# A change to a kernel

A Trainium2 kernel in Tile for eight cores. Each change is traced through the code before it is run; then its result is given, and at the end why.

## The inputs

From the reference program:

~~~python
D_MODEL = 1024
BATCH = 1
SEQ = 512
DEPTH = 2
CTX_LEN = 256
GRID_W = 64
D_MIX = D_MODEL
D_S5 = D_MIX // 2
D_LRU = D_MIX - D_S5
S5_GROUP_CH = 16
S5_GROUPS = D_S5 // S5_GROUP_CH
S5_STATE = 64
LRU_HEADS = 8
LRU_HEAD_DIM = D_LRU // LRU_HEADS
LRU_CONV = 4
LRU_PAD = (2, 1)
LRU_C = 8.0
D_FF = 2816
FFN_CONV = 3
N_DIR = 2
N_MOD = 6
LN_EPS = 1e-6
DEEPNORM_ALPHA = (2 * DEPTH) ** 0.25
DEEPNORM_BETA = (8 * DEPTH) ** -0.25
kernel_name = "hybrid_s5_rglru_convffn_deepnorm_dit"
~~~

## The kernel

This version passes the check below. Parts that the changes do not touch are left out, as marked.

~~~python
import math
import numpy as np
import concourse.bass as bass
from concourse import mybir
AF = mybir.ActivationFunctionType
ALU = mybir.AluOpType
f32 = mybir.dt.float32
bf = mybir.dt.bfloat16
i32 = mybir.dt.int32
MUL, ADD, SUB = ALU.mult, ALU.add, ALU.subtract
ALPHA = 4.0 ** 0.25
EPS = 1e-6
TWO_PI = 2.0 * math.pi
G8 = [list(range(8))]
NTX, NTC, NT = 64, 32, 96
# ... lines 16 to 30 left out
def kernel(tc, ins, outs):
    with tc.sbuf_pool(name="const", bufs=1) as cp, tc.sbuf_pool(name="work", bufs=1) as wp, \
            tc.psum_pool(name="ps", bufs=8) as pp:
        Kern(tc, ins, outs, cp, wp, pp).run()
class Kern:
    def __init__(self, tc, ins, outs, cp, wp, pp):
        self.tc, self.nc, self.ins, self.outs = tc, tc.nc, ins, outs
        self.cp, self.wp, self.pp = cp, wp, pp
        self.L = ins["w_in"].shape[0]
    def bank(self, shape, dt=f32, name="pb"):
        return self.pp.tile(shape, dt, name=name, tag="b")
# ... lines 42 to 48 stand in the diff
            (recv,) = cc.sems
            cc.remote_dma_broadcast_einops(out_ap, in_ap, remote_sem=recv, **kw)
            cc.wait_inc(recv, 16, acquire=[out_ap])
    def pump(self, n=10000):
        while n > 0 and self.bg:
            try:
                if next(self.bg[0]) == "tail":
                    return
                n -= 1
            except StopIteration:
                self.bg.pop(0)
    def gate(self, tile_ap, src_ap):
        self.nc.scalar.copy(tile_ap, src_ap)
    def run(self):
        E = mybir.EngineType
        with self.tc.manual_schedule(engines={E.PE, E.Activation, E.DVE, E.Pool}):
            self.body()
    def body(self):
        L = self.L
        self.bg = []
# ... lines 69 to 91 stand in the diff
            self.inproj(l, nt)
            self.mixers(l, last)
            nt2 = NTX if last else NT
            self.glu_out(l, nt2)
            self.close_stage(l, nt2, 2, "up")
            if not last:
# ... lines 98 to 100 left out
            if not last:
# ... lines 102 to 104 left out
    def zeros(self):
        nc, cp = self.nc, self.cp
        self.R1 = cp.tile([128, 8, 9, 32], bf, name="R1")
        self.R2 = cp.tile([128, 8, 9, 32], bf, name="R2")
        self.bp = cp.tile([128, 8, 32], bf, name="bpad")
        self.A1 = cp.tile([128, 4, 8, 32], bf, name="A1p")
        self.XL = cp.tile([128, 774], bf, name="XL")
# ... lines 112 to 122 stand in the diff
        self.nc.vector.tensor_copy(cols[:, 0:n], p[:])
    def load_first(self):
        nc, ins, cp, L = self.nc, self.ins, self.cp, self.L
# ... lines 126 to 133 left out
        ib = cp.tile([128, 256], bf, name="identb")
        self.identb, self.selP = ib[:, 0:128], ib[0:16, 128:256]
        rm = self.rm
        nc.sync.dma_start(out=rm[0:8, :], in_=ins["c"][0].rearrange("(k p) -> k p", p=128))
        nc.sync.dma_start(out=rm[8:16, :], in_=ins["c_ctx"][:].rearrange("(k p) -> k p", p=128))
        nc.scalar.dma_start(out=ib[:], in_=idb[:, :])
        nc.scalar.dma_start(out=rm[16:16 + 6 * L, :], in_=ins["b_mod"][:, :].rearrange("l (k p) -> (l k) p", p=128))
        wm = cp.tile([128, L, 8, 768], bf, name="wmod", tag="big2")
        self.wmod = [wm[:, l] for l in range(L)]
        self.xrow = self.wp.tile([96, 1024], bf, name="xrow", tag="PB", bufs=1)
        nc.sync.dma_start(out=self.xrow[0:64, :], in_=ins["x"][0])
        nc.sync.dma_start(out=self.xrow[64:96, :], in_=ins["ctx"][0])
        self.load_mod(0)
        self.colM = cp.tile([128, 32], f32, name="colM")
        self.rows_to_cols(rm, 32, self.colM)
        self.onesf = cp.tile([128, 96], f32, name="onesf")
        nc.vector.memset(self.onesf[:], 1.0 / 1024.0)
        self.ones_c = cp.tile([128, 1], bf, name="ones_c")
        nc.vector.memset(self.ones_c[:], 1.0 / 1024.0)
        s4 = np.zeros((4, 2, 128), np.float32)
# ... lines 154 to 160 stand in the diff
        nc.vector.memset(self.ones1[:], 1.0)
        self.junk = cp.tile([128, 1], f32, name="junk")
# ... lines 163 to 169 stand in the diff
            self.nc.sync.dma_start(out=self.wmod[l][:, k:k + 4, :], in_=src[:, k:k + 4, :])
    def load_s5(self):
        nc, ins, cp, L = self.nc, self.ins, self.cp, self.L
# ... lines 173 to 181 left out
        swt = nc.inline_tensor(sw.astype(ml_dtypes.bfloat16), name="swap_bf")
        idf = nc.inline_tensor(np.eye(128, dtype=np.float32), name="ident_f")
        self.rs = rs = cp.tile([32, 128], bf, name="rowS")
        for i, nm in enumerate(("s5_lam_re", "s5_lam_im")):
            nc.gpsimd.dma_start(out=rs[8 * L * i:8 * L * (i + 1), :].rearrange("r (h p) -> r h p", h=2),
                                in_=ins[nm][:, :, :, :].rearrange("l d g p -> (l d g) p").unsqueeze(1).to_broadcast([8 * L, 2, 64]))
        self.logdt = cp.tile([1, 8 * L], bf, name="logdt")
        nc.gpsimd.dma_start(out=self.logdt[:], in_=ins["s5_log_dt"][:, :, :].rearrange("l d g -> (l d g)").unsqueeze(0))
        self.crow = cp.tile([128, self.n_row], f32, name="crow")
# ... lines 191 to 199 stand in the diff
        nc.gpsimd.dma_start(out=A[r:r + 4 * L, :].rearrange("r (h p) -> r h p", h=2),
                            in_=ins["lru_conv_w"][:, :, :].rearrange("l j p -> (l j) p").unsqueeze(1).to_broadcast([4 * L, 2, 64]))
        r += 4 * L
        self.acol["cb"] = r
        nc.gpsimd.dma_start(out=A[r:r + L, :].rearrange("r (h p) -> r h p", h=2),
                            in_=ins["lru_conv_b"][:, :].unsqueeze(1).to_broadcast([L, 2, 64]))
        r += L
        for nm in ("lru_b_a", "lru_b_x", "lru_lam"):
            self.acol[nm] = r
            nc.gpsimd.dma_start(out=A[r:r + L, :].rearrange("l (d p) -> l d p", d=2), in_=ins[nm][:, :, :])
            r += L
        self.acol["D"] = r
        src = ins["s5_d"][:, :].rearrange("l (q p) -> (l q) p", q=2)
        nc.gpsimd.dma_start(out=A[r:r + 2 * L, :].rearrange("r (t p) -> r t p", t=4),
# ... lines 214 to 226 stand in the diff
        self.sgn = cp.tile([128, 2], f32, name="sgn")
        nc.vector.memset(self.sgn[0:64, 0:1], -1.0)
        nc.vector.memset(self.sgn[64:128, 0:1], 1.0)
        nc.vector.memset(self.sgn[0:64, 1:2], 1.0)
        nc.vector.memset(self.sgn[64:128, 1:2], -1.0)
# ... lines 232 to 235 left out
    def load_lru(self):
        nc, ins, cp, L = self.nc, self.ins, self.cp, self.L
        self.colA = cp.tile([128, 32], f32, name="colA")
# ... lines 239 to 253 stand in the diff
        for nm in ("ln1_g", "ln1_b", "ln2_g", "ln2_b"):
            nc.sync.dma_start(out=B[r:r + 8 * L, :], in_=ins[nm][:, :].rearrange("l (k p) -> (l k) p", p=128))
            r += 8 * L
        w = ins["ffn_conv_w"]
        self.bcol["fw"] = r
        for m in range(2):
            nc.sync.dma_start(out=B[r + 9 * L * m:r + 9 * L * (m + 1), :],
# ... lines 261 to 263 left out
        nc.sync.dma_start(out=B[r:r + 9 * L, 0:96], in_=w[:, :, :, 256:352].rearrange("l a b p -> (l a b) p"))
        r += 9 * L
        self.bcol["fb"] = r
        for m in range(2):
            nc.sync.dma_start(out=B[r + L * m:r + L * (m + 1), :], in_=ins["ffn_conv_b"][:, 128 * m:128 * m + 128])
        r += 2 * L
        self.bcol["fb2"] = r
        nc.sync.dma_start(out=B[r:r + L, 0:96], in_=ins["ffn_conv_b"][:, 256:352])
        self.colB = cp.tile([128, 128], f32, name="colB")
        self.rowB = B
# ... lines 274 to 278 left out
    def load_win(self, l):
        nc, cp = self.nc, self.cp
        t = cp.tile([128, 8, 256], bf, name="win", tag="win")
        src = self.ins["w_in"][l].rearrange("(k p) n -> p k n", p=128)
        for j, base in enumerate((0, 1024, 512, 512)):
            nc.sync.dma_start(out=t[:, :, 64 * j:64 * j + 64], in_=src[:, :, bass.ds(self.pid * 64 + base, 64)])
        self.win[l] = t
    def load_layer(self, l, gate):
        nc, cp, ins = self.nc, self.cp, self.ins
# ... lines 288 to 300 left out
    def load_up(self, l, gate):
        nc, cp, ins = self.nc, self.cp, self.ins
# ... lines 303 to 306 left out
        for j, base in enumerate((0, 2816)):
            nc.sync.dma_start(out=wu[:, :, 352 * j:352 * j + 352], in_=src[:, :, bass.ds(self.pid * 352 + base, 352)])
        self.wupt = wu
    def load_down(self, l, half, gate):
        nc, cp, ins = self.nc, self.cp, self.ins
        wd = cp.tile([128, 8, 3, 512], bf, name="wdown", tag=f"big{half + 1}")
        if gate is not None:
            self.gate(wd[0:1, 0, :, 0:1], gate.unsqueeze(2).to_broadcast([1, 3, 1]))
        src = ins["ffn_w_down"][l].rearrange("(r f) n -> f r n", f=352)[:, :, 512 * half:512 * half + 512]
        for m in range(3):
            mm = 128 if m < 2 else 96
            nc.sync.dma_start(out=wd[0:mm, :, m, :], in_=src[128 * m:128 * m + mm])
        self.wdown[half] = wd
    def silu(self):
        nc, cp, L = self.nc, self.cp, self.L
        th = cp.tile([128, 16], f32, name="sil_t")
# ... lines 323 to 330 left out
    def mod(self, l):
        nc, cp, L = self.nc, self.cp, self.L
        p = self.bank([128, 6, 2], f32, "pmod")
        for i in range(6):
            for k in range(8):
                nc.tensor.matmul(p[:, i, :], self.wmod[l][:, k, 128 * i:128 * i + 128], self.sil[:, k, :],
                                 start=(k == 0), stop=(k == 7))
        b = 16 + 6 * l
        nc.vector.tensor_tensor(out=self.mods[:, l, :].rearrange("p (i j) -> p i j", j=2), in0=p[:],
                                in1=self.colM[:, b:b + 6].unsqueeze(2).to_broadcast([128, 6, 2]), op=ADD)
        self.exchange(self.MOD[:, l, :].rearrange("p (r f) -> p r f", r=8), self.mods[:, l, :], repeat="R p f -> S p R f")
# ... lines 342 to 344 left out
        nc, cp, L = self.nc, self.cp, self.L
        V, n = nc.vector, 8 * L
# ... lines 347 to 352 left out
        V.tensor_tensor(out=GV[:, :, :, 1], in0=g, in1=g, op=MUL)
        V.scalar_tensor_tensor(out=GV[:, :, :, 2], in0=g, scalar=2.0, in1=GV[:, :, :, 3], op0=MUL, op1=MUL)
        V.tensor_tensor(out=GV[:, :, :, 4], in0=b, in1=b, op=MUL)
# ... lines 356 to 360 left out
        V.tensor_scalar(out=SV[:, :, 0, 1:4], in0=fl(GV[:])[:, :, 0:3], scalar1=1.0 / 1024, scalar2=None, op0=MUL)
        V.scalar_tensor_tensor(out=SV[:, :, 1, 2:4], in0=fl(GV[:])[:, :, 1:3], scalar=1.0 / 1024, in1=SV[:, :, 0, 2:4],
                               op0=MUL, op1=SUB)
# ... lines 364 to 369 left out
        V.tensor_reduce(out=self.KC[:], in_=p[:].rearrange("p n m c -> p n c m"), axis=mybir.AxisListType.X, op=ADD)
        self.AG = cp.tile([128, 2, 2, n], f32, name="AGB")
        V.tensor_scalar(out=self.AG[:], in0=ln, scalar1=ALPHA, scalar2=None, op0=MUL)
    def vectors(self, l, q):
        nc, cp, L = self.nc, self.cp, self.L
        V = nc.vector
# ... lines 376 to 378 left out
        V.tensor_scalar(out=AV[:, :, :, 2], in0=self.modv(l, q + 1), scalar1=1.0, scalar2=None, op0=ADD)
# ... lines 380 to 393 left out
        nc, cp = self.nc, self.cp
# ... lines 395 to 406 left out
    def send(self, parts, nt, rows_fn, first=None, between=None):
        cp, wp = self.cp, self.wp
        self.H = [wp.tile([128, 8, 4, nt], bf, name=f"H{h}", tag=f"H{h}", bufs=1) for h in range(2)]
        self.Rw = wp.tile([16, 8, nt], bf, name="Rw", tag="Rw", bufs=1)
        Hf = [h[:].rearrange("p r k n -> p r (k n)") for h in self.H]
        with self.tc.collective(replica_groups=G8, shared_outs=[Hf[0], Hf[1], self.Rw[:]], sems=3) as cc:
            def rows(rw):
                cc.remote_dma_broadcast_einops(self.Rw[:], rw[:], remote_sem=cc.sems[2], repeat="R p f -> S p R f")
                cc.wait_inc(cc.sems[2], 16, acquire=[self.Rw[:]])
            if first is not None:
                rows(first)
            for h in range(2):
                hs = parts(h)
                cc.remote_dma_broadcast_einops(Hf[h], hs[:].rearrange("p k n -> p (k n)"), remote_sem=cc.sems[h],
                                               repeat="R p f -> S p R f")
                cc.wait_inc(cc.sems[h], 16, acquire=[Hf[h]])
            if first is None:
                rows(rows_fn())
    def token_scales(self, nt):
        self.PB = self.wp.tile([128, 768], f32, name="PB", tag="PB", bufs=1)
        self.rhs_rows = [self.Rw[0:8, :, a:b] for j, a, b in self.segs(nt)]
        for j, a, b in self.segs(nt):
            n = 8 * (b - a)
            p = self.bank([128, n], f32, "pPB")
            self.nc.tensor.matmul(p[:].rearrange("p (r n) -> p r n", r=8), self.selP, self.Rw[:, :, a:b], start=True, stop=True)
            self.nc.scalar.copy(self.PB[:, 512 * j:512 * j + n], p[:])
    def squares(self, t, h, nt):
        nc = self.nc
        s = slice(4 * h, 4 * h + 4)
        nc.scalar.copy(self.tb[:, s, :], t[:, s, 0:nt])
        nc.scalar.activation(self.sq[:, s, :], t[:, s, 0:nt], AF.Square)
    def col1(self, nm, n=1, dt=f32):
        return self.wp.tile([96, n], dt, name=nm, tag="c_" + nm, bufs=1)
    def std(self, D, nt, out, meanwhile=None):
        V = self.nc.vector
        ve, R = self.col1("ve"), self.wp.tile([96, 1], f32, name="rstd", tag="c_rstd", bufs=4)
        V.tensor_scalar(out=ve[0:nt], in0=D, scalar1=0.0, scalar2=EPS, op0=ALU.min, op1=SUB)
# ... lines 444 to 450 left out
        V = nc.vector
# ... lines 452 to 465 left out
    def token_rows(self, nt, ln, between=None, before=None):
        nc = self.nc
        V = nc.vector
# ... lines 469 to 479 left out
        else:
            kc = self.KC[0:nt, ln, :]
            nC, w3, u, E2, nM2, D2 = (self.col1(x, n)[0:nt] for x, n in
# ... lines 483 to 496 left out
            s2 = self.col1("s2")[0:nt]
            R2 = self.std(D2, nt, s2, shifted)
# ... lines 499 to 506 left out
        V.tensor_tensor(out=be[0:nt, 9:10], in0=P, in1=be[0:nt, 8:9], op=SUB)
        if between is not None:
            between()
        pr = self.bank([16, nt], f32, "prow")
        nc.tensor.matmul(pr[:], be[0:nt, :], self.identb[0:nt, 0:nt], start=True, stop=True)
        rw = self.wp.tile([16, nt], bf, name="rows", tag="rows", bufs=1)
        V.tensor_copy(rw[:], pr[:])
        return rw
    def new_squares(self, nt):
        self.tb = self.wp.tile([128, 8, nt], bf, name="tb16", tag="w1", bufs=9)
        self.sq = self.wp.tile([128, 8, nt], bf, name="sq16", tag="sq16", bufs=1)
    def scaled(self, t, h, nt):
        nc = self.nc
        hs = self.wp.tile([128, 4, nt], bf, name="hs", tag="hs", bufs=2)
        s = slice(4 * h, 4 * h + 4)
        for j, a, b in self.segs(nt):
# ... lines 523 to 537 stand in the diff
        nc = self.nc
        s = slice(4 * h, 4 * h + 4)
        G = self.modv(l, gq)
        for j, a, b in self.segs(nt):
            nc.vector.tensor_tensor(out=t[:, s, a:b], in0=self.mix[h][:, :, a:b],
                                    in1=G[:, s, j:j + 1].to_broadcast([128, 4, b - a]), op=MUL)
        nc.vector.tensor_tensor(out=t[:, s, :], in0=t[:, s, :], in1=self.XA[:, s, 0:nt], op=ADD)
    def close_stage(self, l, nt, gq, key):
        nc = self.nc
        V = nc.vector
        n, idx = (0, l) if gq == 2 else (1, self.L + l)
        t = self.tmp([128, 8, nt], f32, "dn")
        self.new_squares(nt)
        self.warm(AF.Sqrt)
        def part(h):
            self.residual(l, nt, gq, h, t)
            hs = self.scaled(t, h, nt)
            self.squares(t, h, nt)
            return hs
        if key == "up":
            before, begin, rest = None, (lambda: self.up_begin(0, nt)), (lambda: self.up_half(1, (0, 1)))
        else:
            before, begin, rest = ((lambda: self.in_half(l + 1, 0, (0,))), (lambda: self.in_half(l + 1, 0, (1, 2, 3))),
                                   (lambda: self.in_half(l + 1, 1)))
        self.send(part, nt, lambda: self.token_rows(nt, idx, begin, before))
        rest()
        M, R = self.M_R
        loc = self.wp.tile([96, 4], bf, name="loc", tag="loc", bufs=1)[0:nt]
        nMR = self.col1("nMR")[0:nt]
        V.scalar_tensor_tensor(out=nMR, in0=M, scalar=-1.0, in1=R, op0=MUL, op1=MUL)
        V.tensor_copy(loc[:, 0:1], R)
        V.tensor_copy(loc[:, 2:3], nMR)
        V.tensor_tensor(out=loc[:, 1:2], in0=R, in1=loc[:, 0:1], op=SUB)
        V.tensor_tensor(out=loc[:, 3:4], in0=nMR, in1=loc[:, 2:3], op=SUB)
        self.token_scales(nt)
# ... lines 573 to 581 stand in the diff
            pl = self.bank([4, nt], f32, "ploc")
            nc.tensor.matmul(pl[:], loc, self.identb[0:nt, 0:nt], start=True, stop=True)
            lr = self.wp.tile([4, nt], bf, name="locr", tag="locr", bufs=1)
            V.tensor_copy(lr[:], pl[:])
            pb = self.bank([128, 2, nt], f32, "pRM")
            for c in range(2):
                nc.tensor.matmul(pb[:, c, :], self.sel4[:, c, :], lr[:], start=True, stop=True)
            rm = self.wp.tile([128, 2, nt], f32, name="rm", tag="rm", bufs=1)
            V.tensor_copy(rm[:], pb[:])
            bc = lambda c: rm[:, c:c + 1, :].to_broadcast([128, 8, nt])
            nc.gpsimd.tensor_tensor(out=t[:], in0=t[:], in1=bc(0), op=MUL)
            nc.gpsimd.tensor_tensor(out=t[:], in0=t[:], in1=bc(1), op=ADD)
        def affine():
            for k in range(8):
                o = 8 * l + k
                V.tensor_scalar(out=XA[:, k, :], in0=t[:, k, :], scalar1=self.AG[:, n, 0, o:o + 1],
                                scalar2=self.AG[:, n, 1, o:o + 1], op0=MUL, op1=ADD)
        self.broadcast = broadcast
        self.affine = affine
    def reduce_angle(self, x, n, cp, name, two=False):
        nc = self.nc
        ni = self.tmp([128, n], i32, name + "i") if n > 100 else cp.tile([128, n], i32, name=name + "i", tag=f"ri{n}", bufs=1)
        nc.vector.tensor_scalar(out=ni[:], in0=x, scalar1=1.0 / TWO_PI, scalar2=None, op0=MUL)
        c1 = float(np.float32(6.28125)) if two else float(np.float32(TWO_PI))
        c2 = TWO_PI - 6.28125
        r = self.tmp([128, n], f32, name + "r") if n > 100 else cp.tile([128, n], f32, name=name + "r", tag=f"rr{n}", bufs=2)
        nc.vector.scalar_tensor_tensor(out=r[:], in0=ni[:], scalar=-c1, in1=x, op0=MUL, op1=ADD)
        if two:
            nc.vector.scalar_tensor_tensor(out=r[:], in0=ni[:], scalar=-c2, in1=r[:], op0=MUL, op1=ADD)
        pi = float(np.nextafter(np.float32(math.pi), np.float32(0)))
        nc.vector.tensor_scalar(out=r[:], in0=r[:], scalar1=pi, scalar2=-pi, op0=ALU.min, op1=ALU.max)
        return r
    def sincos(self, r, n, s_out, c_out, name):
        nc = self.nc
        a = self.tmp([128, n], f32, name + "a")
        nc.scalar.activation(s_out, r[:], AF.Sin)
        nc.scalar.activation(a[:], r[:], AF.Abs)
        nc.scalar.activation(c_out, a[:], AF.Sin, scale=-1.0, bias=self.halfpi[:])
    def s5_common(self):
        nc, cp, wp, L = self.nc, self.cp, self.wp, self.L
        n = 8 * L
        lr = self.colS[:, 0:n]
        li = self.colS[:, n:2 * n]
        p = self.bank([128, n], f32, "pdt")
        nc.tensor.matmul(p[:], self.ones1[:], self.logdt[:], start=True, stop=True)
        T = lambda nm: cp.tile([128, n], f32, name="s5" + nm)
        V, TT = nc.vector, nc.vector.tensor_tensor
        dt, rho, th = T("dt"), T("rho"), T("th")
        nc.scalar.activation(dt[:], p[:], AF.Exp)
        TT(out=rho[:], in0=lr, in1=dt[:], op=MUL)
# ... lines 632 to 662 stand in the diff
        phr = self.reduce_angle(ph8[:], n, wp, "ph")
# ... lines 664 to 708 stand in the diff
        self.c1 = cp.tile([128, n, 16], f32, name="c1t")
        self.c2 = cp.tile([128, n, 16], f32, name="c2t")
        yield
        yield from self.s5_layer(0)
    def s5_layer(self, l):
        nc = self.nc
        V, TT = nc.vector, nc.vector.tensor_tensor
        o = slice(8 * l, 8 * l + 8)
        B1 = self.B1[:, o, :]
        pB2 = self.bank([128, 8, 16], f32, "pB2")
        nc.tensor.matmul(pB2[:].rearrange("p a b -> p (a b)"), self.swap[:], B1.rearrange("p a b -> p (a b)"), start=True, stop=True)
        bR, bI, bRs, bIs = (t[:, o].unsqueeze(2).to_broadcast([128, 8, 16]) for t in self.beta_cols)
        u, u2 = self.tmp([128, 8, 16], f32, "ub"), self.tmp([128, 8, 16], f32, "ub2")
        b1, b2 = self.b1[:, o, :], self.b2[:, o, :]
        TT(out=b1, in0=B1, in1=bR, op=MUL)
        TT(out=u[:], in0=pB2[:], in1=bIs, op=MUL)
        TT(out=b2, in0=pB2[:], in1=bRs, op=MUL)
        TT(out=u2[:], in0=B1, in1=bI, op=MUL)
        TT(out=b1, in0=b1, in1=u[:], op=ADD)
        TT(out=b2, in0=b2, in1=u2[:], op=SUB)
        yield
        for v, dst in ((0, self.c1), (1, self.c2)):
            pc = self.bank([128, 128], f32, "pc")
            for i in range(2):
                nc.tensor.matmul(pc[64 * i:64 * i + 64, :], self.crows[:, l, i if v == 0 else 1 - i, :], self.identb[:],
                                 start=True, stop=True, skip_group_check=True)
            sc = self.sgn[:, 1:2] if v == 0 else -1.0
            nc.scalar.activation(dst[:, o, :].rearrange("p a b -> p (a b)"), pc[:], AF.Copy if v else AF.Identity, scale=sc)
        yield
    def s5_prep(self, l):
        nc, cp, wp = self.nc, self.cp, self.wp
        o = 8 * l
        R1, R2, bp = self.R1, self.R2, self.bp
        def grp(t3, g2):
            return t3.rearrange("p (a b) c -> p a b c", b=2)[:, :, g2]
        def cmul(eng, dst, a, n, ne, eo, g2, x, y, op):
# ... lines 745 to 752 stand in the diff
            return lambda: eng.tensor_tensor(out=out, in0=ta[:], in1=tb[:], op=op)
        def series(todo):
# ... lines 755 to 765 stand in the diff
        SIN = cp.tile([128, 2, 4, 97], f32, name="SIN", tag="SIN")
        A8 = cp.tile([128, 2, 4, 97], f32, name="A8", tag="A8")
        ang = self.tmp([128, 776], f32, "angk")
        def angles():
            for d in range(2):
                oo = o + 4 * d
                nc.vector.tensor_tensor(out=ang[:, 388 * d:388 * d + 388].rearrange("p (g q) -> p g q", g=4),
                                        in0=self.phi[:, oo:oo + 4].unsqueeze(2).to_broadcast([128, 4, 97]),
                                        in1=self.kidx[:, d, :].unsqueeze(1).to_broadcast([128, 4, 97]), op=MUL)
                nc.gpsimd.tensor_copy(A8[:, d], self.r8[:, oo:oo + 4].unsqueeze(2).to_broadcast([128, 4, 97]))
                yield
            nc.gpsimd.memset(A8[:, 0, :, 0:1], 0.0)
            nc.gpsimd.memset(A8[:, 1, :, 96:97], 0.0)
            r = self.reduce_angle(ang[:], 776, wp, "rk")
            yield
            fl = lambda t: t[:].rearrange("p d g q -> p (d g q)")
            self.sincos(r, 776, fl(SIN), fl(COS), "rk")
            yield
        LS1 = cp.tile([128, 8, 2, 128], bf, name="LS1", tag="LS1")
        LS2 = cp.tile([128, 8, 2, 128], bf, name="LS2", tag="LS2")
        A1 = self.A1
# ... lines 787 to 800 left out
        TO = cp.tile([128, 2, 2, 256], bf, name="TO", tag="TO")
        self.s5 = dict(LS1=LS1, LS2=LS2, R1=R1, R2=R2, TO=TO, COS=COS, SIN=SIN, A8=A8)
        def response(pr_):
            p = self.bank([128, 2, 256], f32, "pto")
            for tau in range(8):
                hp, t4 = tau // 4, tau % 4
                first = True
                for d in range(2):
                    for g2 in range(2):
# ... lines 810 to 816 left out
                        nc.tensor.matmul(out, bp[:, dg, :], rhs.rearrange("p a b -> p (a b)"),
                                         start=(first and hp == 0), stop=True, skip_group_check=True)
                        first = False
            D = self.acol["D"] + 2 * l + pr_
            for hp in range(2):
                for h in range(2):
                    src = p[:, hp, 128 * h:128 * h + 128]
                    dst = TO[:, pr_, hp, 128 * h:128 * h + 128]
                    if h == hp:
                        nc.vector.scalar_tensor_tensor(out=dst, in0=self.identf[:], scalar=self.colA[:, D:D + 1],
                                                       in1=src, op0=MUL, op1=ADD)
                    else:
                        nc.scalar.copy(dst, src)
        def blocks():
            for g2 in range(2):
                nc.vector.tensor_copy(grp(bp[:], g2)[:, :, 16 * g2:16 * g2 + 16], grp(self.b1[:, o:o + 8, :], g2))
        if l == 0:
            for _ in r_products(nc.gpsimd, R2, self.c2, self.c1, SUB):
                pass
            yield from a_products(0)
            state_weights(0)
# ... lines 838 to 847 stand in the diff
            blocks()
            yield from r_products(nc.vector, R1, self.c1, self.c2, ADD)
            yield from r_products(nc.vector, R2, self.c2, self.c1, SUB)
            yield from a_products(0)
            yield "tail"
            state_weights(0)
            yield from a_products(1)
# ... lines 855 to 857 left out
            yield from angles()
    def lru_common(self):
        nc, cp, L = self.nc, self.cp, self.L
        self.rows_to_cols(self.rowL, 32, self.colA)
        a = self.acol
        lam = self.colA[:, a["lru_lam"]:a["lru_lam"] + L]
        T = lambda nm: cp.tile([128, L], f32, name="lru" + nm)
        na, e, ln, rl, sp = T("na"), T("e"), T("ln"), T("rl"), T("sp")
        nc.vector.scalar_tensor_tensor(out=na[:], in0=lam, scalar=-1.0, in1=lam, op0=MUL, op1=ALU.min)
        nc.scalar.activation(e[:], na[:], AF.Exp)
        nc.scalar.activation(ln[:], e[:], AF.Ln, bias=self.one_c[:])
        nc.vector.tensor_scalar(out=rl[:], in0=lam, scalar1=-1.0, scalar2=0.0, op0=MUL, op1=ALU.max)
        nc.vector.tensor_tensor(out=sp[:], in0=rl[:], in1=ln[:], op=ADD)
        self.sp4, self.sm4, self.hba, self.hbx = T("sp4"), T("sm4"), T("hba"), T("hbx")
        nc.vector.tensor_scalar(out=self.sp4[:], in0=sp[:], scalar1=4.0, scalar2=None, op0=MUL)
        nc.vector.tensor_scalar(out=self.sm4[:], in0=sp[:], scalar1=-4.0, scalar2=None, op0=MUL)
        for dst, nm in ((self.hba, "lru_b_a"), (self.hbx, "lru_b_x")):
            nc.vector.tensor_scalar(out=dst[:], in0=self.colA[:, a[nm]:a[nm] + L], scalar1=0.5, scalar2=None, op0=MUL)
# ... lines 876 to 883 stand in the diff
        self.fb = []
        for m in range(3):
            for t in range(9):
                c = b["fw"] + 9 * L * m + l * 9 + t if m < 2 else b["fw2"] + l * 9 + t
                nc.vector.tensor_scalar(out=self.fd[:, t, m, :], in0=self.identb[:], scalar1=self.colB[:, c:c + 1],
# ... lines 889 to 891 left out
    def x_in(self):
        nc = self.nc
        p = self.bank([128, 8, 96], bf, "pxt")
        for k in range(8):
            nc.tensor.transpose(p[:, k, :], self.xrow[:, 128 * k:128 * k + 128], self.identb[0:96, 0:96])
        self.x0 = self.tmp([128, 8, 96], bf, "x0")
        nc.vector.tensor_copy(self.x0[:], p[:])
        self.XA = self.wp.tile([128, 8, 96], f32, name="XA", tag="XA", bufs=2)
        def affine():
            nc.gpsimd.tensor_scalar(out=self.XA[:], in0=self.x0[:], scalar1=ALPHA, scalar2=None, op0=MUL)
        self.affine, self.broadcast = affine, None
    def in_half(self, l, h, pieces=(0, 1, 2, 3)):
        nc, W = self.nc, self.win[l]
        if h == 0 and 0 in pieces:
            self.pin = [[self.bank([128, 512], f32, f"px{m}"), self.bank([128, 256], f32, f"pc{m}")] for m in range(2)]
        for i, (m, (j, a, b)) in enumerate((m, seg) for m in (1, 0) for seg in self.segs(NT)):
            if i in pieces:
                o = self.pin[m][j][:].rearrange("p (r n) -> p r n", r=8)
                for k in range(4):
                    nc.tensor.matmul(o, W[:, 4 * h + k, 128 * m:128 * m + 128], self.H[h][:, :, k, a:b],
                                     start=(h == 0 and k == 0), stop=False, skip_group_check=True)
# ... lines 913 to 921 stand in the diff
                nc.tensor.matmul(ps[m][j][:].rearrange("p (r n) -> p r n", r=8), wj[:, 128 * m:128 * m + 128], self.rhs_rows[j],
                                 start=False, stop=True, skip_group_check=True)
        XL, PB = self.XL, self.PB
        self.ug = self.tmp([128, 768], bf, "ug")
        V = nc.vector
        self.warm(AF.Exp)
        V.tensor_tensor(out=XL[:, 261:773], in0=ps[1][0][:], in1=PB[:, 0:512], op=MUL)
        V.tensor_tensor(out=XL[:, 2:258], in0=ps[1][1][:], in1=PB[:, 512:768], op=MUL)
        V.tensor_tensor(out=self.ug[:, 256:768], in0=ps[0][0][:], in1=PB[:, 0:512], op=MUL)
        V.tensor_tensor(out=self.ug[:, 0:256], in0=ps[0][1][:], in1=PB[:, 512:768], op=MUL)
        if l + 1 < self.L:
            self.load_win(l + 1)
# ... lines 934 to 940 stand in the diff
        pxc = self.bank([128, 512], f32, "xcx")
        pcc = self.bank([128, 256], f32, "xcc")
        for p, a, n in ((pxc, 259, 512), (pcc, 0, 256)):
            for j in range(4):
                PE.matmul(p[:], self.cdiag[:, 4 * l + j, :], XL[:, a + j:a + j + n], start=(j == 0), stop=(j == 3))
        U = self.wp.tile([128, 2, 192], bf, name="U", tag="U")
# ... lines 947 to 949 left out
        XC = tmp([128, 768], bf, "XC")
        cb = self.colA[:, self.acol["cb"] + l:self.acol["cb"] + l + 1]
        for p, a, b in ((pxc, 256, 768), (pcc, 0, 256)):
            ACT.activation(XC[0:64, a:b], p[0:64, :], AF.Identity, bias=cb[0:64])
            ACT.activation(XC[64:128, a:b][:, ::-1], p[64:128, :], AF.Identity, bias=cb[64:128])
        mz = self.wp.tile([128, 3, 4, 97], f32, name="mz", tag="mz", bufs=1)
        Z = [mz[:, 0], mz[:, 1]]
        IX = [mz[:, 2], tmp([128, 4, 97], f32, "IX1", tag="IX1", bufs=1)[:]]
        G.memset(Z[0][:, :, 0:1], 0.0)
        G.memset(Z[1][:, :, 96:97], 0.0)
        CG = tmp([128, 2, 4, 97], bf, "CG")
        SG = tmp([128, 2, 4, 97], bf, "SG")
        def states(d):
            ps = []
            for v, LS in ((0, s5["LS1"]), (1, s5["LS2"])):
                p = self.bank([128, 4, 96], f32, f"s{v}")
                for g in range(4):
                    segs = ((0, 192, 0),) if d == 0 else ((64, 192, 0), (0, 64, 64))
                    for a, b, o in segs:
                        n = (b - a) // 2
                        for h in range(2):
                            PE.matmul(p[:, g, o:o + n], LS[:, d * 4 + g, h, :], U[:, g // 2, a + h:b:2],
# ... lines 972 to 974 left out
            z2 = tmp([128, 4, 96], f32, "z2", tag="w1", bufs=9)
            V.tensor_tensor(out=Z[d][:, :, zs], in0=ps[0][:], in1=COS[:, d, :, zs], op=MUL)
            V.tensor_tensor(out=z2[:], in0=ps[1][:], in1=SIN[:, d, :, zs], op=MUL)
            G.tensor_tensor(out=Z[d][:, :, zs], in0=Z[d][:, :, zs], in1=z2[:], op=ADD)
        def gates(Wt, dst, hb):
            for a, n in ((256, 512), (0, 256)):
                pg = self.bank([128, n], f32, "pg")
                PE.matmul(pg[:], Wt[:, l, :], XC[:, a:a + n], start=True, stop=True)
# ... lines 983 to 993 stand in the diff
        ACT.activation(av[:], thr[:], AF.Exp, scale=sm, bias=sm)
        ACT.activation(a2[:], av[:], AF.Square)
        ACT.activation(tq[:], thr[:], AF.Tanh, scale=sp, bias=sp)
        V.scalar_tensor_tensor(out=thi[:], in0=thi[:], scalar=1.0, in1=XC[:], op0=ADD, op1=MUL)
        fl = lambda t: t.rearrange("p g q -> p (g q)")
        V.tensor_tensor_scan(fl(IX[0]), fl(A8[:, 0]), fl(Z[0]), 0.0, MUL, ADD)
        G.tensor_tensor(out=CG[:, 0], in0=IX[0], in1=COS[:, 0], op=MUL)
        V.tensor_tensor(out=SG[:, 0], in0=IX[0], in1=SIN[:, 0], op=MUL)
        V.tensor_tensor_scan(fl(IX[1])[:, ::-1], fl(A8[:, 1])[:, ::-1], fl(Z[1])[:, ::-1], 0.0, MUL, ADD)
        G.tensor_tensor(out=CG[:, 1], in0=IX[1], in1=COS[:, 1], op=MUL)
        V.scalar_tensor_tensor(out=a2[:], in0=a2[:], scalar=1.0, in1=tq[:], op0=ADD, op1=MUL)
        V.tensor_tensor(out=SG[:, 1], in0=IX[1], in1=SIN[:, 1], op=MUL)
        self.pump()
        if self.broadcast is not None:
            self.broadcast()
        ACT.activation(tq[:], a2[:], AF.Sqrt, scale=0.25)
# ... lines 1010 to 1016 stand in the diff
        HS = tmp([128, 768], bf, "HS")
        V.tensor_tensor_scan(HS[:], av[:], thi[:], 0.0, MUL, ADD)
        py = self.bank([128, 2, 2, 96], f32, "py")
        for pr in range(2):
            for h in range(2):
# ... lines 1022 to 1024 left out
                for d in range(2):
                    for R, X in ((s5["R2"], SG), (s5["R1"], CG)):
# ... lines 1027 to 1035 left out
                for i, (w, x, a, b) in enumerate(mm):
                    PE.matmul(py[:, pr, h, a:b], w, x, start=(i == 0), stop=(i == len(mm) - 1), skip_group_check=True)
# ... lines 1038 to 1044 left out
        nt = NTX if last else NT
# ... lines 1046 to 1050 left out
        V.tensor_tensor(out=Y[64:128, :, 0:NTX], in0=hv(HL, 256, 768), in1=hv(gg, 256, 768), op=MUL)
# ... lines 1052 to 1065 left out
    def glu_out(self, l, nt):
        nc = self.nc
        Yr = self.Yr
        th = self.tmp([64, 8, nt], bf, "thg")
# ... lines 1070 to 1116 left out
    def ffn(self, l, nt):
# ... lines 1118 to 1121 left out
        PB, V = self.PB, nc.vector
# ... lines 1123 to 1168 left out
        self.ar = self.wp.tile([128, 8, 3 * 96], bf, name="actr", tag="actr")
# ... lines 1170 to 1175 left out
    def down(self, l, nt):
        nc = self.nc
        A = self.ar[:].rearrange("p r (m n) -> p r m n", m=3)
# ... lines 1179 to 1191 left out
        nc, l, nt = self.nc, self.L - 1, NTX
        V = nc.vector
        rows = self.cp.tile([64, 2, 1024], bf, name="gbrow", tag="wup")
        for i, nm in enumerate(("ln2_g", "ln2_b")):
# ... lines 1196 to 1210 left out
        V.scalar_tensor_tensor(out=D[:, 0:1], in0=S[:, 0:1], scalar=S[:, 0:1], in1=S[:, 4:5], op0=MUL, op1=SUB)
# ... lines 1212 to 1214 left out
        V.scalar_tensor_tensor(out=nMR, in0=S[:, 0:1], scalar=-1.0, in1=R, op0=MUL, op1=MUL)
# ... lines 1216 to 1230 left out
~~~

## The check

Each version is built for the chip and then run in the instruction-level simulator with its race detector on. The run must end, and the outputs must be finite and agree with the reference within bounds. A version can fail by a data race, a semaphore race, a deadlock, NaN or inf, wrong values, a read of memory that it has not written, or a refusal by the build. The simulator fills memory that was never written with NaN and refuses most reads of bytes that still belong to an earlier tile. Tile gives a tile its slot at its first write; tiles of one tag take their slots in the order in which the code first writes them, while other ready work may be reordered; a deadlock over slots is found when the kernel is built. The race detector takes semaphore waits and drains, with what follows from them, as order. Queue order serves between TensorE's matmuls and transposes, except in the row-tile case below; on another engine it does not order a compute instruction's write after an earlier compute instruction's read, whatever the distance. It also counts as data races, when nothing orders them, two engines on one PSUM bank and 32-partition quadrant, reads included; two matmuls from different row tiles of one tiling mode into one bank and quadrant; and two Pool instructions in which different Q7 cores both read or both write the same 16 partitions, the cores being counted from each operand's start partition. A wait on an engine's compute instruction covers its earlier compute instructions. Most reads of SBUF or PSUM bytes last written under another tensor's name are refused, padding included.

## Change 1, to the kernel above

~~~diff
--- before.py
+++ after.py
@@ -42,7 +42,7 @@
     def tmp(self, shape, dt=f32, name="tmp", tag=None, bufs=None):
         if tag is None:
             n = int(np.prod(shape[1:]))
-            tag, bufs = ("w3", 5) if dt in (f32, i32) else ("w1", 9)
+            tag, bufs = ("w3", 4) if dt in (f32, i32) and n > 384 else ("w1", 9)
         return self.wp.tile(shape, dt, name=name, tag=tag, bufs=bufs)
     def exchange(self, out_ap, in_ap, **kw):
         with self.tc.collective(replica_groups=G8, shared_outs=[out_ap], sems=1) as cc:
@@ -69,23 +69,35 @@
         self.zeros()
         self.load_first()
         self.load_s5()
+        self.load_win(0)
         self.load_lru()
         self.silu()
+        nc = self.nc
+        nc.gpsimd.memset(self.R2[:], 0.0)
+        nc.gpsimd.memset(self.R1[:], 0.0)
         self.rows_to_cols(self.rs, 16 * L, self.colS)
         self.bg = [self.s5_common(), self.s5_prep(0)]
+        self.pump(3)
+        self.x_in()
+        self.pump(4)
+        self.mod(0)
+        nc.gpsimd.memset(self.XL[:], 0.0)
         self.pump(2)
-        self.x_in()
-        self.pump(2)
-        rw = self.open_rows(NT)
-        self.pump(2)
-        self.mod(0)
-        self.pump(1)
+        self.new_squares(NT)
+        for h in range(2):
+            self.squares(self.x0, h, NT)
         self.vectors(0, 0)
-        self.open_stage(NT, rw)
+        self.open_stage(NT)
         self.pump()
         self.corrections("in", 0)
+        self.token_scales(NT)
         self.load_late()
         self.lru_common()
+        nc.gpsimd.memset(self.up[:], 0.0)
+        nc.gpsimd.memset(self.upc[:], 0.0)
+        self.in_half(0, 0)
+        self.in_half(0, 1)
+        self.pump()
         nt = NT
         for l in range(L):
             last = l == L - 1
@@ -112,11 +124,9 @@
         self.up = cp.tile([128, 3, 10, 66], bf, name="upad")
         self.upc = cp.tile([128, 3, 258], bf, name="upadc")
         self.rm = cp.tile([32, 128], bf, name="rowM")
-        nc.vector.memset(self.rm[:], 0.0)
-        for t in (self.A1[:].rearrange("p a b c -> p (a b c)"), self.R1[:].rearrange("p a b c -> p (a b c)"),
-                  self.R2[:].rearrange("p a b c -> p (a b c)"), self.bp[:].rearrange("p a b -> p (a b)"), self.XL[:],
-                  self.up[:].rearrange("p a b c -> p (a b c)"), self.upc[:].rearrange("p a b -> p (a b)")):
-            nc.vector.memset(t.bitcast(f32), 0.0)
+        self.rowL = cp.tile([32, 128], bf, name="rowL")
+        for t in (self.rm, self.rowL, self.A1, self.bp):
+            nc.vector.memset(t[:], 0.0)
     def rows_to_cols(self, rows, n, cols):
         p = self.bank([128, n], bf, "ptr")
         self.nc.tensor.transpose(p[:], rows[0:n, :], self.identb[0:n, 0:n])
@@ -154,7 +164,7 @@
         s4[0:2, 0], s4[2:4, 1] = 1.0, 1.0
         s4t = nc.inline_tensor(s4.reshape(4, 256).astype(b16), name="sel4_bf")
         self.sel4 = cp.tile([4, 2, 128], bf, name="sel4")
-        nc.sync.dma_start(out=self.sel4[:].rearrange("p a b -> p (a b)"), in_=s4t[:, :])
+        self.s4t = s4t
         self.beta = cp.tile([96, 16], bf, name="beta")
         nc.vector.memset(self.beta[:], 0.0)
         self.ones1 = cp.tile([1, 128], bf, name="ones1")
@@ -163,7 +173,6 @@
         self.half1 = cp.tile([1, 96], bf, name="half1")
         nc.vector.memset(self.half1[:], 0.5)
         self.win, self.wup, self.wdown = {}, {}, {}
-        self.load_win(0)
     def load_mod(self, l):
         src = self.ins["w_mod"][l].rearrange("(k p) n -> p k n", p=128)
         for k in range(0, 8, 4):
@@ -191,9 +200,7 @@
         nc.gpsimd.dma_start(out=self.crow[:], in_=cr[0, :].partition_broadcast(128))
         self.kidx = self.crow[:, 0:194].rearrange("p (d q) -> p d q", d=2)
         self.eidx = self.crow[:, 194:228].rearrange("p (d q) -> p d q", d=2)
-        A = cp.tile([32, 128], bf, name="rowL")
-        nc.vector.memset(A[:], 0.0)
-        self.rowL = A
+        A = self.rowL
         self.acol = {}
         r = 0
         self.acol["cw"] = r
@@ -214,13 +221,13 @@
                             in_=src.unsqueeze(1).to_broadcast([2 * L, 4, 32]))
         r += 2 * L
         self.swap = cp.tile([128, 128], bf, name="swap")
-        nc.gpsimd.dma_start(out=self.swap[:], in_=swt[:, :])
+        nc.sync.dma_start(out=self.swap[:], in_=swt[:, :])
         self.B1 = cp.tile([128, 8 * L, 16], bf, name="B1")
         for i, nm in enumerate(("s5_b_re", "s5_b_im")):
-            nc.gpsimd.dma_start(out=self.B1[64 * i:64 * i + 64], in_=ins[nm][:, :, :, :, :].rearrange("l d g p c -> p (l d g) c"))
+            nc.sync.dma_start(out=self.B1[64 * i:64 * i + 64], in_=ins[nm][:, :, :, :, :].rearrange("l d g p c -> p (l d g) c"))
         self.crows = cp.tile([128, L, 2, 64], bf, name="crows")
         for i, nm in enumerate(("s5_c_re", "s5_c_im")):
-            nc.gpsimd.dma_start(out=self.crows[:, :, i, :], in_=ins[nm][:, :, :, :, :].rearrange("l d g c p -> (d g c) l p"))
+            nc.sync.dma_start(out=self.crows[:, :, i, :], in_=ins[nm][:, :, :, :, :].rearrange("l d g c p -> (d g c) l p"))
         self.identf = cp.tile([128, 128], f32, name="identf")
         nc.gpsimd.dma_start(out=self.identf[:], in_=idf[:, :])
         self.colS = cp.tile([128, 32], f32, name="colS")
@@ -239,15 +246,16 @@
         self.WA = cp.tile([128, L, 128], bf, name="WA")
         self.WX = cp.tile([128, L, 128], bf, name="WX")
         for t, nm in ((self.WA, "lru_w_a"), (self.WX, "lru_w_x")):
-            nc.vector.memset(t[:], 0.0)
+            nc.gpsimd.memset(t[:], 0.0)
             for d in range(2):
                 nc.sync.dma_start(out=t[64 * d:64 * d + 64, :, 64 * d:64 * d + 64],
                                   in_=ins[nm][:, d, 0, :, :].rearrange("l i j -> i l j"))
     def load_late(self):
         nc, ins, cp, L = self.nc, self.ins, self.cp, self.L
         gate = self.PB[0:1, 0:1]
+        nc.sync.dma_start(out=self.sel4[:].rearrange("p a b -> p (a b)"), in_=self.s4t[:, :])
         B = cp.tile([128, 128], bf, name="rowB")
-        nc.gpsimd.memset(B[:], 0.0)
+        nc.vector.memset(B[:], 0.0)
         self.gate(B[0:1, 0:1], gate)
         r = 0
         self.bcol = {"ln": 0}
@@ -523,15 +531,8 @@
             nc.vector.tensor_tensor(out=hs[:, :, a:b], in0=t[:, s, a:b],
                                     in1=self.Af[:, s, j:j + 1].to_broadcast([128, 4, b - a]), op=MUL)
         return hs
-    def open_rows(self, nt):
-        self.new_squares(nt)
-        for h in range(2):
-            self.squares(self.x0, h, nt)
-        return self.token_rows(nt, None)
-    def open_stage(self, nt, rw):
-        self.send(lambda h: self.scaled(self.x0, h, nt), nt, None, first=rw)
-        self.token_scales(nt)
-        self.in_begin = None
+    def open_stage(self, nt):
+        self.send(lambda h: self.scaled(self.x0, h, nt), nt, lambda: self.token_rows(nt, None))
     def warm(self, func):
         self.nc.scalar.activation(self.junk[:], self.one_c[:], func)
     def residual(self, l, nt, gq, h, t):
@@ -573,9 +574,9 @@
         gate = self.PB[0:1, 0:1]
         if key == "up":
             self.load_down(l, 0, gate)
+            self.load_down(l, 1, gate)
         else:
             self.load_layer(l + 1, gate)
-            self.load_down(l + 1, 1, gate)
         XA = self.wp.tile([128, 8, nt], f32, name="XA", tag="XA", bufs=2)
         self.XA = XA
         def broadcast():
@@ -632,31 +633,38 @@
         TT(out=th[:], in0=li, in1=dt[:], op=MUL)
         yield
         E1, Th, em1 = T("E1"), T("Th"), T("em1")
-        nc.scalar.activation(E1[:], rho[:], AF.Exp)
-        nc.scalar.activation(Th[:], rho[:], AF.Tanh, scale=0.5)
-        V.scalar_tensor_tensor(out=em1[:], in0=E1[:], scalar=1.0, in1=Th[:], op0=ADD, op1=MUL)
-        yield
-        self.rho = rho
-        thr = self.reduce_angle(th[:], n, wp, "tha", two=True)
-        self.thr = T("thr")
-        V.tensor_copy(self.thr[:], thr[:])
-        yield
         self.PR = cp.tile([128, n, 17], f32, name="PR")
         self.PI = cp.tile([128, n, 17], f32, name="PI")
         mag = self.tmp([128, n * 17], f32, "mag")
         ang = self.tmp([128, n * 17], f32, "ang")
         rm = self.tmp([128, n * 17], f32, "rm")
-        for l in range(L):
-            for d in range(2):
-                o = (l * 2 + d) * 4
-                ex = self.eidx[:, d, :].unsqueeze(1).to_broadcast([128, 4, 17])
-                TT(out=ang[:, o * 17:(o + 4) * 17].rearrange("p (g e) -> p g e", g=4),
-                   in0=self.thr[:, o:o + 4].unsqueeze(2).to_broadcast([128, 4, 17]), in1=ex, op=MUL)
-                TT(out=rm[:, o * 17:(o + 4) * 17].rearrange("p (g e) -> p g e", g=4),
-                   in0=rho[:, o:o + 4].unsqueeze(2).to_broadcast([128, 4, 17]), in1=ex, op=MUL)
+        def powers(dst, base):
+            TT(out=dst[:].rearrange("p (l d g e) -> p l d g e", l=L, d=2, g=4)[:, :, d],
+               in0=base[:].rearrange("p (l d g) -> p l d g", l=L, d=2)[:, :, d].unsqueeze(3).to_broadcast([128, L, 4, 17]),
+               in1=self.eidx[:, d, :].unsqueeze(1).unsqueeze(1).to_broadcast([128, L, 4, 17]), op=MUL)
+        self.rho = rho
+        nc.scalar.activation(E1[:], rho[:], AF.Exp)
+        nc.scalar.activation(Th[:], rho[:], AF.Tanh, scale=0.5)
+        for d in range(2):
+            powers(rm, rho)
         nc.scalar.activation(mag[:], rm[:], AF.Exp)
         self.r8 = T("r8")
         nc.scalar.activation(self.r8[:], rho[:], AF.Exp, scale=8.0)
+        yield
+        thr = self.reduce_angle(th[:], n, wp, "tha", two=True)
+        self.thr = T("thr")
+        V.tensor_copy(self.thr[:], thr[:])
+        s2, sth = T("s2"), T("sth")
+        nc.scalar.activation(s2[:], self.thr[:], AF.Sin, scale=0.5)
+        nc.scalar.activation(sth[:], self.thr[:], AF.Sin)
+        V.scalar_tensor_tensor(out=em1[:], in0=E1[:], scalar=1.0, in1=Th[:], op0=ADD, op1=MUL)
+        yield
+        for d in range(2):
+            powers(ang, self.thr)
+        ar = self.reduce_angle(ang[:], n * 17, wp, "an")
+        sn = self.tmp([128, n * 17], f32, "sn17")
+        cs = self.tmp([128, n * 17], f32, "cs17")
+        self.sincos(ar, n * 17, sn[:], cs[:], "an")
         yield
         ph8 = T("ph8")
         V.tensor_scalar(out=ph8[:], in0=self.thr[:], scalar1=8.0, scalar2=None, op0=MUL)
@@ -664,45 +672,34 @@
         self.phi = T("phi")
         V.tensor_copy(self.phi[:], phr[:])
         yield
-        ar = self.reduce_angle(ang[:], n * 17, wp, "an")
+        q, a_r, a_i = T("q"), T("a_r"), T("a_i")
+        m2, m3 = T("m2"), T("m3")
+        TT(out=q[:], in0=s2[:], in1=s2[:], op=MUL)
+        TT(out=m2[:], in0=lr, in1=lr, op=MUL)
+        TT(out=m3[:], in0=li, in1=li, op=MUL)
+        TT(out=q[:], in0=q[:], in1=E1[:], op=MUL)
+        TT(out=m2[:], in0=m2[:], in1=m3[:], op=ADD)
+        TT(out=a_i[:], in0=E1[:], in1=sth[:], op=MUL)
+        V.scalar_tensor_tensor(out=a_r[:], in0=q[:], scalar=-2.0, in1=em1[:], op0=MUL, op1=ADD)
+        rec = T("rec")
+        V.reciprocal(rec[:], m2[:])
         yield
-        s2, sth = T("s2"), T("sth")
-        nc.scalar.activation(s2[:], self.thr[:], AF.Sin, scale=0.5)
-        nc.scalar.activation(sth[:], self.thr[:], AF.Sin)
-        sn = self.tmp([128, n * 17], f32, "sn17")
-        cs = self.tmp([128, n * 17], f32, "cs17")
-        self.sincos(ar, n * 17, sn[:], cs[:], "an")
+        bR, bI, t1, t2 = T("bR"), T("bI"), T("t1"), T("t2")
+        sg = self.sgn[:, 0:1]
+        bIs, bRs = T("bIs"), T("bRs")
+        TT(out=bR[:], in0=a_r[:], in1=lr, op=MUL)
+        TT(out=t1[:], in0=a_i[:], in1=li, op=MUL)
+        TT(out=bI[:], in0=a_i[:], in1=lr, op=MUL)
+        TT(out=t2[:], in0=a_r[:], in1=li, op=MUL)
+        TT(out=bR[:], in0=bR[:], in1=t1[:], op=ADD)
+        TT(out=bI[:], in0=bI[:], in1=t2[:], op=SUB)
+        TT(out=bR[:], in0=bR[:], in1=rec[:], op=MUL)
+        TT(out=bI[:], in0=bI[:], in1=rec[:], op=MUL)
+        V.tensor_scalar(out=bRs[:], in0=bR[:], scalar1=sg, scalar2=None, op0=MUL)
+        V.tensor_scalar(out=bIs[:], in0=bI[:], scalar1=sg, scalar2=None, op0=MUL)
         flat = lambda t: t[:].rearrange("p a b -> p (a b)")
         TT(out=flat(self.PR), in0=mag[:], in1=cs[:], op=MUL)
         TT(out=flat(self.PI), in0=mag[:], in1=sn[:], op=MUL)
-        yield
-        q, a_r, a_i = T("q"), T("a_r"), T("a_i")
-        TT(out=q[:], in0=s2[:], in1=s2[:], op=MUL)
-        TT(out=q[:], in0=q[:], in1=E1[:], op=MUL)
-        V.scalar_tensor_tensor(out=a_r[:], in0=q[:], scalar=-2.0, in1=em1[:], op0=MUL, op1=ADD)
-        yield
-        TT(out=a_i[:], in0=E1[:], in1=sth[:], op=MUL)
-        m2, m3 = T("m2"), T("m3")
-        TT(out=m2[:], in0=lr, in1=lr, op=MUL)
-        TT(out=m3[:], in0=li, in1=li, op=MUL)
-        TT(out=m2[:], in0=m2[:], in1=m3[:], op=ADD)
-        rec = T("rec")
-        V.reciprocal(rec[:], m2[:])
-        yield
-        bR, bI, t1 = T("bR"), T("bI"), T("t1")
-        TT(out=bR[:], in0=a_r[:], in1=lr, op=MUL)
-        TT(out=t1[:], in0=a_i[:], in1=li, op=MUL)
-        TT(out=bR[:], in0=bR[:], in1=t1[:], op=ADD)
-        TT(out=bR[:], in0=bR[:], in1=rec[:], op=MUL)
-        TT(out=bI[:], in0=a_i[:], in1=lr, op=MUL)
-        TT(out=t1[:], in0=a_r[:], in1=li, op=MUL)
-        TT(out=bI[:], in0=bI[:], in1=t1[:], op=SUB)
-        TT(out=bI[:], in0=bI[:], in1=rec[:], op=MUL)
-        yield
-        sg = self.sgn[:, 0:1]
-        bIs, bRs = T("bIs"), T("bRs")
-        V.tensor_scalar(out=bIs[:], in0=bI[:], scalar1=sg, scalar2=None, op0=MUL)
-        V.tensor_scalar(out=bRs[:], in0=bR[:], scalar1=sg, scalar2=None, op0=MUL)
         self.beta_cols = bR, bI, bRs, bIs
         self.b1 = cp.tile([128, n, 16], f32, name="b1t")
         self.b2 = cp.tile([128, n, 16], f32, name="b2t")
@@ -745,8 +742,9 @@
             pick = lambda t: grp(t[:, o + a:o + a + n], g2)
             P = lambda t: pick(t)[:, :, eo:eo + ne].unsqueeze(3).to_broadcast([128, n // 2, ne, 16])
             Q = lambda t: pick(t).unsqueeze(2).to_broadcast([128, n // 2, ne, 16])
-            ta = self.tmp([128, n // 2, ne, 16], f32, "ta", tag="w1", bufs=9)
-            tb = self.tmp([128, n // 2, ne, 16], f32, "tb", tag="w1", bufs=9)
+            tag, bufs = ("cm", 2) if eng is nc.gpsimd else ("w1", 9)
+            ta = self.tmp([128, n // 2, ne, 16], f32, "ta", tag=tag, bufs=bufs)
+            tb = self.tmp([128, n // 2, ne, 16], f32, "tb", tag=tag, bufs=bufs)
             eng.tensor_tensor(out=ta[:], in0=P(self.PR), in1=Q(x), op=MUL)
             eng.tensor_tensor(out=tb[:], in0=P(self.PI), in1=Q(y), op=MUL)
             out = dst.rearrange("p (a b) e c -> p a b e c", b=2)[:, :, g2, :, 16 * g2:16 * g2 + 16]
@@ -755,11 +753,15 @@
             last = None
             for args in todo:
                 add = cmul(*args)
+                if args[0] is nc.gpsimd:
+                    add()
+                    add = None
                 if last is not None:
                     last()
                 last = add
                 yield
-            last()
+            if last is not None:
+                last()
         def r_products(eng, R, x, y, op):
             return series([(eng, R[:, a:a + 4], a, 4, 9, 8, g2, x, y, op) for g2 in range(2) for a in (0, 4)])
         COS = cp.tile([128, 2, 4, 97], f32, name="COS", tag="COS")
@@ -838,10 +840,10 @@
             yield from angles()
             yield from a_products(1)
             state_weights(1)
+            blocks()
+            for _ in r_products(nc.gpsimd, R1, self.c1, self.c2, ADD):
+                pass
             yield "tail"
-            blocks()
-            yield from r_products(nc.vector, R1, self.c1, self.c2, ADD)
-            yield
             response(0)
             response(1)
         else:
@@ -876,8 +878,7 @@
         self.cdiag = cp.tile([128, 4 * L, 128], bf, name="cdiag")
         for q in range(4 * L):
             c = a["cw"] + q
-            nc.vector.tensor_scalar(out=self.cdiag[:, q, :], in0=self.identb[:], scalar1=self.colA[:, c:c + 1],
-                                    scalar2=None, op0=MUL)
+            nc.scalar.activation(self.cdiag[:, q, :], self.identb[:], AF.Identity, scale=self.colA[:, c:c + 1])
     def ffn_prep(self, l):
         nc, cp, b, L = self.nc, self.cp, self.bcol, self.L
         self.fd = cp.tile([128, 9, 3, 128], bf, name="fdiag", tag="fdiag")
@@ -913,9 +914,6 @@
     def inproj(self, l, nt):
         nc = self.nc
         wj = self.wj
-        if l == 0:
-            self.in_half(l, 0)
-            self.in_half(l, 1)
         ps = self.pin
         for m in (1, 0):
             for j, a, b in self.segs(NT):
@@ -934,7 +932,7 @@
     def mixers(self, l, last):
         nc = self.nc
         ug, XL = self.ug, self.XL
-        V, ACT, G, PE = nc.vector, nc.scalar, nc.gpsimd, nc.tensor
+        V, ACT, G, PE = nc.vector, nc.scalar, nc.gpsimd if l else nc.vector, nc.tensor
         s5 = self.s5
         COS, SIN, A8 = s5["COS"], s5["SIN"], s5["A8"]
         tmp = self.tmp
@@ -983,11 +981,9 @@
                 ACT.activation(dst[:, a:a + n], pg[:], AF.Tanh, scale=0.5, bias=hb[:, l:l + 1])
         thr, thi = tmp([128, 768], f32, "thr"), tmp([128, 768], bf, "thi")
         states(0)
-        self.pump(2)
         gates(self.WA, thr, self.hba)
         gates(self.WX, thi, self.hbx)
         states(1)
-        self.pump(2)
         av, tq = tmp([128, 768], f32, "av"), tmp([128, 768], bf, "tq")
         a2 = tmp([128, 768], bf, "a2")
         sp, sm = self.sp4[:, l:l + 1], self.sm4[:, l:l + 1]
@@ -1010,7 +1006,6 @@
         if l == 0:
             for k in range(1, self.L):
                 self.mod(k)
-                self.load_down(0, 1, None)
             self.ln_consts()
         self.vectors(l, 3)
         V.tensor_tensor(out=thi[:], in0=thi[:], in1=tq[:], op=MUL)
~~~

### Trace

1. Hunks in order.
 - `tmp`: float tiles of at most 384 elements move from "w3" to "w1"; "w3" drops from 5 to 4 slots.
 - `body`: `load_win(0)`, `mod(0)`, `x_in`, squares and the first `in_half` pair move; R1, R2, XL, up and upc are zeroed on Pool.
 - `zeros`: only rm, rowL, A1 and bp stay on Vector.
 - `load_first`, `load_late`: the `sel4` load moves; B is zeroed on Vector.
 - `load_s5`: swap, B1 and crows load from SP.
 - `load_lru`: WA and WX are zeroed on Pool.
 - `open_stage`: rows are now sent after the halves.
 - `close_stage`: both `load_down` calls sit under "up".
 - `s5_common`: reordered, with `powers` and new tile `t2`.
 - `cmul`, `series`: Pool gets tag "cm" with 2 slots and adds at once.
 - `s5_prep(0)`: R1 moves to Pool before "tail".
 - `lru_common`: cdiag moves to ScalarE.
 - `inproj`, `mixers`: `in_half`, two `pump(2)` calls and a `load_down` go; G is Vector for l = 0.

2. Does "w1" overflow its slot size? 384 floats take 1536 bytes; `CG` of 776 bf16 already takes 1552. `powers` tiles hold 16·17 = 272 floats, 1088 bytes. The slot size does not grow.

3. Can nine "w1" slots deadlock at the start? First writes run `rm`, `mag` (pump(3)), `x0`, then in pump(4) `ang`, `ani`, `anr`, `sn`, the Abs tile, `cs`: nine tiles. The tenth is `ub` in `s5_layer`. By then `rm` ended at `nc.scalar.activation(mag[:], rm[:], AF.Exp)`, `ang` at the reduction, and `mag`, `cs`, `sn` at the PR and PI products, all issued earlier and none waiting on `ub`. Only `x0` is long-lived, then `tb16` joins. Vector `cmul` pairs hold at most four more.

4. Can four "w3" slots deadlock? In `angles` the order is `angk`, `rki`, `rkr`, `rka`; `angk` and `rki` are finished by the scalar_tensor_tensor and hold back nothing. With one live `dn` the count before `rka` is four, and two are free once `rkr` is written. In `mixers`, `thr`, `av` and a live `dn` make three. Lines 1070 to 1168 are left out, so any float tiles there cannot be counted.

5. Does pumping finish things in order? `s5_common` yields seven times, `s5_layer(0)` twice. pump(3) ends after em1, pump(4) after c1/c2 are declared, pump(2) after c1/c2 are written. The next `pump()` pops that generator and runs `s5_prep(0)` to "tail". Then `lru_common` fills colA, and the last `pump()` runs `response(0)` and `response(1)`, which read `self.colA[:, D:D + 1]`. colA is written before it is read, and TO is complete before `mixers`.

6. Do the removed `pump(2)` calls leave layer 1 short? `states(0)` reads LS1 and COS before the first removed pump, so those needed earlier completion already. The remaining `self.pump()` precedes the `py` matmuls that use R1, R2 and TO. For layer 0 the list is empty by then.

7. `powers`: dst viewed as [p, l, d, g, e] and indexed at d gives [128, 2, 4, 17]. base gives [128, 2, 4] plus a broadcast 17; eidx gives [128, 17] broadcast over l and g. Three free dims match `cmul`'s operands. Offset (l·2+d)·4·17 equals the old loop's. The arithmetic after it is the old formulas: `t2` only replaces the reused `t1`, and bI still subtracts a_r·li.

8. Does `cm` with two slots hang? `ta` and `tb` take both; `add()` runs at once in `series`, so the next `ta` waits only on an earlier Pool instruction. The old delayed add would have needed four slots; the branch `if args[0] is nc.gpsimd` prevents that. With the last item on Pool, `last` is None and the new guard skips it. `cmul` operands span all 128 partitions from 0, so each Q7 core touches its own 16. Operands are PR, PI, c1, c2, R1 and R2, with the temporaries `ta` and `tb`, all SBUF, and the Trainium skill bars Pool only from PSUM.

9. First writes. R1 and R2 are zeroed on Pool before any product. bp and A1 are zeroed in `zeros`. rowL is zeroed whole there before the DMA rows. XL is zeroed before `inproj` writes 2:258 and 261:773, leaving the pads zero. up and upc are zeroed before the layer loop, and no earlier printed line uses them. `sel4` is first read in `broadcast`, which is None until `close_stage`, later than `load_late`.

10. `load_late` reads PB at `gate`; `token_scales(NT)` now precedes it. PB shares its single slot with `xrow`, last read by the `x_in` transposes, issued earlier. `corrections` now runs before `token_scales`; its lines 395 to 406 are left out, so a PB or `rhs_rows` read there cannot be excluded. `in_begin` has no printed reader.

11. Opening send: `vectors` comes after `mod(0)`, so `scaled` has its coefficients. `squares` fill tb and sq before `token_rows(nt, None)`. Rows follow the halves through `if first is None: rows(rows_fn())`, the form that `close_stage` uses, with separate semaphores 0, 1 and 2.

12. PSUM: `pin` holds four banks from `in_half(0, 0)` to the products in `inproj`. The two response tiles add two, making six of eight. win is loaded before `corrections` and `in_half`. Each (m, j) group has its own bank and starts once at h = 0, k = 0, so another group's flag clear cannot reach it.

13. `load_down(l, 1, gate)`: "big2" holds wmod until `mod(1)` in the layer-0 `mixers`, and `close_stage(..., "up")` follows. In layer 1 the slot's last reader is `down(0)`, already issued. Both halves are set before `down`. The gate broadcast [1, 3, 1] suits either half.

14. Engines. cdiag's ScalarE form uses a [128, 1] float scale, allowed by the Trainium skill's ScalarE page; Identity with a pointer scale also appears in `s5_layer`. G as Vector may do the printed memsets and tensor_tensor ops, whose inputs share a start partition. The skill's DMA page allows casts only from GpSimd. `swap` loads a bf16 inline tensor into bf16. B1 and crows are bf16 tiles; other inputs, x and lru_w_a among them, already load to bf16 tiles from SP, which points to bf16 inputs, though the s5_b and s5_c dtype is not printed.

15. Space: "w3" gives back one slot of 3104 bytes. "cm" adds about 2·1152 for the printed products, and `t2` adds 64. The sum shrinks by some 700 bytes unless the left-out a_products tiles are larger.

16. No fault follows from the printed lines. The riskiest new access is `response` reading colA from the moved pump, closed by `self.lru_common()` standing before the last `self.pump()`. The remaining doubt is slot pressure in the left-out ffn lines and the left-out body of `corrections`. The forecast is a pass.

Verdict before the run: it passes the check (chance of passing: 78 in 100).

### Result

The version passed the check.

## Why change 1 passed

A near version read memory that it had not written, or went out of bounds:

~~~text
concourse.bass_interp.WorkerFailure: Worker process crashed during simulation: 1 (exit code 1), 2 (exit code 1), 3 (exit code 1), 4 (exit code 1), 5 (exit code 1), 6 (exit code 1), 7 (exit code 1), 8 (exit code 1)
Worker 1 raised RuntimeError: Attempt to read data for sbuf tensor upad_110 (id: 11) accessed memory that's partially uninitialized
(The other workers' errors are in this exception's `raised`, and on stderr.)
~~~

From that version to this one:

~~~diff
--- before.py
+++ after.py
@@ -94,4 +94,6 @@
         self.load_late()
         self.lru_common()
+        nc.gpsimd.memset(self.up[:], 0.0)
+        nc.gpsimd.memset(self.upc[:], 0.0)
         self.in_half(0, 0)
         self.in_half(0, 1)
~~~

The change takes `self.up`, `self.upc`, `self.XL`, `self.R1` and `self.R2` out of the zeroing loop in `zeros`, so each needs a new write, before its first reader, of every byte that is read and that nothing else writes first. For `up` and `upc` those writes are `nc.gpsimd.memset(self.up[:], 0.0)` and `nc.gpsimd.memset(self.upc[:], 0.0)`, issued after `self.lru_common()` and ahead of the layer loop. Both cover the tile whole.

The near version differs from this one only in lacking those two lines. Worker 1 there stopped with "sbuf tensor upad_110 ... partially uninitialized"; `upad` is the name of `self.up`, `[128, 3, 10, 66]`. "Partially" says that some of the bytes read had been written and others not. Likely the interior is written and the convolution reads the border too, but the lines that write and read the tile are left out. In the kernel before the change, the Vector memset in `zeros` covered them.

The message does not name `upadc`, and no run of a version lacking only the `upc` memset is shown. The rule is the checker's, as the message shows of this read: most reads of bytes never written are refused. R1, R2 and XL have their own Pool memsets ahead of their printed users.

On a chip. No chip run of this version is shown, and a pass in the simulator leaves that open.

The trace in hindsight. Step 9 decided it: "up and upc are zeroed before the layer loop", and the near version shows the `up` memset to be needed. Step 16 instead called `response` reading colA the riskiest access; its order also holds. The pass settles, for the simulator, the doubts on slots in step 4, `corrections` in step 10, input dtypes in step 14 and space in step 15. Those steps rested on left-out lines or unprinted dtypes; step 9 did not see the reader of `up` either.

To carry over. When a change takes tiles out of a shared zeroing loop, list each removed tile and find the line that now writes all of it, borders included, before its first reader.
